# A change to a kernel

A Trainium2 kernel in Tile. Each change is traced through the code before it is run; then its result is given, and at the end why.

## The inputs

From the reference program:

~~~python
D_MODEL = 1024
BATCH = 1
SEQ = 512
DEPTH = 1
MEM_LEN = 256
EPS = 1e-6
SSD_HEADS = 16
SSD_HEAD_DIM = 64
SSD_WIDTH = SSD_HEADS * SSD_HEAD_DIM
SSD_GROUPS = 4
SSD_STATE = 128
CONV_WIDTH = 4
SSD_CHUNK = 128
CONV_CH = SSD_WIDTH + 2 * SSD_GROUPS * SSD_STATE
DA_HEADS = 8
DA_HEAD_DIM = 64
DA_V_DIM = 2 * DA_HEAD_DIM
DA_WIDTH = DA_HEADS * DA_V_DIM
Q_BLOCK = 128
NUM_BUCKETS = 32
MAX_DISTANCE = 128
IN_SIZES = (SSD_WIDTH, CONV_CH, SSD_HEADS, DA_WIDTH, DA_WIDTH, DA_WIDTH)
IN_WIDTH = SSD_WIDTH + CONV_CH + SSD_HEADS + 3 * DA_WIDTH
MIX_WIDTH = SSD_WIDTH + DA_WIDTH
CROSS_HEADS = 4
CROSS_HEAD_DIM = D_MODEL // CROSS_HEADS
D_FF = 2816
kernel_name = 'hymba_ssd_diffattn_macaron_layer'
~~~

The reference program's inputs, by name, type and shape:

~~~text
x: float32 [1, 512, 1024]
mem: float32 [1, 256, 1024]
norm_ffn1_w: float32 [1, 1024]
ffn1_w_in: float32 [1, 1024, 5632]
ffn1_w_out: float32 [1, 2816, 1024]
norm_mix_w: float32 [1, 1024]
w_in_mix: float32 [1, 1024, 6160]
conv_w: float32 [1, 4, 2048]
conv_b: float32 [1, 2048]
dt_bias: float32 [1, 16]
a_log: float32 [1, 16]
d_skip: float32 [1, 16]
ssd_norm_w: float32 [1, 1024]
lambda_q1: float32 [1, 64]
lambda_k1: float32 [1, 64]
lambda_q2: float32 [1, 64]
lambda_k2: float32 [1, 64]
subln_w: float32 [1, 128]
rel_bias: float32 [32, 8]
w_out_mix: float32 [1, 2048, 1024]
norm_cross_w: float32 [1, 1024]
norm_mem_w: float32 [1, 1024]
w_cq: float32 [1, 1024, 1024]
w_ck: float32 [1, 1024, 1024]
w_cv: float32 [1, 1024, 1024]
w_co: float32 [1, 1024, 1024]
norm_ffn2_w: float32 [1, 1024]
ffn2_w_in: float32 [1, 1024, 5632]
ffn2_w_out: float32 [1, 2816, 1024]
norm_final_w: float32 [1024]
~~~

## The kernel

This version passes the check below. Parts that the changes do not touch are left out, as marked.

~~~python
from contextlib import ExitStack, contextmanager
from itertools import chain, islice
import math
import numpy as np
import concourse.bass as bass
import concourse.tile as tile
from concourse import mybir
from concourse.masks import make_identity, make_upper_triangular
F32 = mybir.dt.float32
R32 = mybir.dt.float32r
AF = mybir.ActivationFunctionType
ALU = mybir.AluOpType
AX = mybir.AxisListType
P = 128
T = 512
D = 1024
KT = D // P
NF = 22
MEM = 256
EPS = 1e-6
NPLAIN = 6
THIRDS = ((0, 6), (6, 8), (14, 8))
NUM_BUCKETS = 32
MAX_DISTANCE = 128
RW = 640
NSLOT = 53
NHALF = 20
LEAD = 4
W = {"h0": 3.4, "hs": 3.3, "hv": 3.0, "hp": 6.75}
W |= {"g0": 8.28, "gc": 0.75, "gx": 0.92, "gb": 2.59, "gs": 0.51, "ga": 4.0, "gd": 6.9, "gy": 0.38, "gq": 11.02, "gn": 6.52}
W |= {"v": 21.8, "c0": 4.97, "cs": 3.0, "ct": 4.82}
SPLIT, AHEAD = 5, 2
MASKED = 8e30
B11, B12, B21, B22 = range(4)
LAMBDA_INIT = 0.8 - 0.6 * math.exp(-0.3 * 0)
C_FFN1, C_MIX, C_CROSS, C_MEM, C_FFN2, C_SSD = (8 * i for i in range(6))
C_CONVB = 48
C_CONVW = 64
C_SUBLN = 128
C_DSKIP = 129
NPAR = 137
class Order:
    def __init__(self):
        self.t = 0.0
        self.dense = []
        self.chains = []
    def add(self, gen):
        self.dense.append(gen)
    def spawn(self, gen, after=0.0):
        self.chains.append([self.t + after, gen])
    def step(self, c):
        try:
            c[0] = self.t + next(c[1])
        except StopIteration:
            self.chains.remove(c)
    def run(self):
        blocked = None
        while self.dense or self.chains:
            ready = [c for c in self.chains if c[0] <= self.t]
            if ready:
                self.step(ready[0])
                continue
            if blocked is not None and blocked():
                blocked = None
            if self.dense and blocked is None:
                try:
                    blocked = next(self.dense[0])
                except StopIteration:
                    self.dense.pop(0)
                continue
            c = min(self.chains, key=lambda c: c[0])
            self.t = max(self.t, c[0])
            self.step(c)
def body(tc, a, dbg=None):
    nc = tc.nc
    ctx = ExitStack()
    ctx.enter_context(tc.manual_schedule(engines={mybir.EngineType.SP, mybir.EngineType.Pool}))
    cp = ctx.enter_context(tc.tile_pool(name="cp", bufs=1))
    wp = ctx.enter_context(tc.tile_pool(name="wp", bufs=3))
    sp = ctx.enter_context(tc.tile_pool(name="sp", bufs=NSLOT))
    tiny = ctx.enter_context(tc.tile_pool(name="tiny", bufs=6))
    acc_p = ctx.enter_context(tc.tile_pool(name="accp", bufs=4, space=bass.MemoryType.PSUM))
    aux_p = ctx.enter_context(tc.tile_pool(name="auxp", bufs=4, space=bass.MemoryType.PSUM))
    dram = ctx.enter_context(tc.tile_pool(name="dram", bufs=1, space=bass.MemoryType.DRAM))
    uid = [0]
    def nm(s):
        uid[0] += 1
        return f"{s}_{uid[0]}"
    def s2(s, dt=F32, shape=(P, T)):
        if math.prod(shape[1:]) <= T // 2:
            return sp.tile(list(shape), dt, tag="s1", name=nm(s), bufs=NHALF)
        return sp.tile(list(shape), dt, tag="s2", name=nm(s))
    def s4(s):
        return sp.tile([P, 4, T // 2], F32, tag=s, name=nm(s), bufs=1)
    def small(s, n, bufs=None):
        return tiny.tile([P, n], F32, tag=s, name=nm(s), bufs=bufs)
    def acc(s, shape=(P, T)):
        return acc_p.tile(list(shape), F32, tag="acc", name=nm(s))
    def aux(s, shape=(P, T)):
        return aux_p.tile(list(shape), F32, tag="aux", name=nm(s))
    def dump(name, t):
        if dbg and name in dbg:
            nc.sync.dma_start(dbg[name], t.bitcast(F32) if t.dtype == R32 else t)
    last, start, last_sum, recent, newest, newest_mm = [], [], [], [], [], []
    V, S, G = nc.vector, nc.scalar, nc.gpsimd
    od = Order()
    def mm(out, w, x, start, stop):
        od.t += (1 if w.dtype == R32 else 4) * (x.free_size() + 8) / 2400
        newest_mm[:] = [nc.tensor.matmul(out, w, x, start=start, stop=stop).ins]
    def transpose(out, x):
        od.t += 2 * (P + 8) / 2400
        nc.tensor.transpose(out, x, ident)
    def split_into(hi, lo, src, scale=None):
        if scale is None:
            return (
                S.activation(hi, src, AF.Copy),
                V.tensor_tensor(lo, src, hi.bitcast(F32), ALU.subtract),
            )
        return (
            S.activation(hi, src, AF.Copy, scale=scale),
            V.scalar_tensor_tensor(lo, src, scale, hi.bitcast(F32), ALU.mult, ALU.subtract),
        )
    def split(s, src, scale=None, half=False, n=T):
        if half:
            both = s2(s, R32, (P, 2, T // 2))
            hi, lo = both[:, 0], both[:, 1]
        else:
            hi, lo = s2(s + "h", R32, (P, n)), s2(s + "l", R32, (P, n))
        last[:] = [i.ins for i in split_into(hi, lo, src, scale)]
        return hi, lo
    def load_w(src, n=D):
        raw = wp.tile([P, n], F32, tag="wr", name=nm("wr"), bufs=6)
        nc.sync.dma_start(raw, src)
        hi = wp.tile([P, n], R32, tag="wh", name=nm("wh"))
        lo = wp.tile([P, n], R32, tag="wl", name=nm("wl"))
        with ExitStack() as after:
            for i in start:
                after.enter_context(tc.issue_after(i))
            recent[:] = [i.ins for i in split_into(hi, lo, raw)]
        return hi, lo
    @contextmanager
    def behind(ins):
        with ExitStack() as after:
            for i in ins:
                after.enter_context(tc.issue_after(i))
            yield
    H = T // 2
    S1, S2, S3, S4 = "S1", "S2", "S3", "S4"
    def halves(t):
        return t.rearrange("p (f t) -> p f t", f=2)
    def hl(pair, sl):
        return pair[0][:, sl], pair[1][:, sl]
    def sums_of(b11, b21, b22, b12, pair=None):
        return next(r for r in sums_in_steps(b11, b21, b22, b12, pair) if r)
    def sums_in_steps(b11, b21, b22, b12, pair=None):
        s31, s24 = s2("s31"), s2("s24")
        if pair is None:
            V.tensor_tensor(s31[:, :H], b11, b21, ALU.subtract)
            V.tensor_tensor(s31[:, H:], b21, b22, ALU.subtract)
        else:
            V.tensor_tensor(halves(s31), *pair, ALU.subtract)
        raw = s31
        if pair is not None:
            s31 = split("s31", raw)
        V.tensor_tensor(s24[:, :H], raw[:, H:], b11, ALU.subtract)
        V.tensor_tensor(s24[:, H:], s24[:, :H], b12, ALU.add)
        if pair is None:
            s31 = split("s31", raw)
        yield
        s24 = split("s24", s24)
        lo, hi = slice(0, H), slice(H, T)
        yield {S3: hl(s31, lo), S1: hl(s31, hi), S2: hl(s24, lo), S4: hl(s24, hi)}
    def block_sums(k0, gain, blocks):
        fe, fo = s2("fe"), s2("fo")
        V.tensor_scalar(fe, x[k0], par[:, gain + k0 : gain + k0 + 1], None, ALU.mult)
        V.tensor_scalar(fo, x[k0 + 1], par[:, gain + k0 + 1 : gain + k0 + 2], None, ALU.mult)
        return blocks | sums_of(fe[:, :H], fe[:, H:], fo[:, H:], fo[:, :H])
    def normed_blocks(k0, c, row):
        fe, fo = s2("fe"), s2("fo")
        for k, f in ((k0, fe), (k0 + 1, fo)):
            V.scalar_tensor_tensor(f, x[k], par[:, c + k : c + k + 1], row, ALU.mult, ALU.mult)
        b11 = [s2("h11" + p_, R32, (P, H)) for p_ in "hl"]
        split_into(*b11, fe[:, :H])
        odd = split("hn", fo)
        blocks = {"11": tuple(b11), "12": hl(odd, slice(0, H)), "22": hl(odd, slice(H, T))}
        return blocks | sums_of(fe[:, :H], fe[:, H:], fo[:, H:], fo[:, :H])
    def add_product(ps, w, xs, which, first, ks=None, fs=range(2)):
        wh, wl = w
        n = len(xs)
        for f in fs:
            out = ps[:, f * H : (f + 1) * H]
            for kp in ks or range(n):
                wc = slice((f * n + kp) * P, (f * n + kp + 1) * P)
                xh, xl = xs[kp][which]
                for j, (a_, b_) in enumerate(((wh, xh), (wh, xl), (wl, xh))):
                    od.t += (H + 32) / 2400
                    newest_mm[:] = [nc.tensor.matmul(out, a_[:, wc], b_, start=first and f == 0 and kp == 0 and j == 0, stop=kp == n - 1 and j == 2, skip_group_check=True).ins]
                yield
    def raw_w(src, *more, n=D):
        raw = wp.tile([P, n], F32, tag="wr", name=nm("wr"), bufs=6)
        nc.sync.dma_start(raw, src)
        for m in more:
            last_sum[:] = [G.dma_start(raw, m, accum_op=ALU.add).ins]
        return raw
    def split_w(raw):
        hi = wp.tile([P, raw.shape[1]], R32, tag="wh", name=nm("wh"))
        lo = wp.tile([P, raw.shape[1]], R32, tag="wl", name=nm("wl"))
        newest[:] = [split_into(hi, lo, raw)[0].ins]
        return hi, lo
    def quad(xs, src, ready, fresh=False, last=False):
        b12, b11, b22, b21 = src[0], src[1], src[2], src[3]
        m1 = raw_w(b11)
        if ready:
            t, t2, m2, m7, m3 = raw_w(ready[0]), raw_w(ready[1]), raw_w(b21), raw_w(b12, b22), raw_w(b22)
            t4 = m2
        else:
            t, m3, m2, m7 = raw_w(b12, b11), raw_w(b22), raw_w(b21), raw_w(b12, b22)
            t2 = t4 = t
        a_ps = acc("qa")
        e_ps = acc("qe")
        b_ps = acc("qb")
        w1, w5 = split_w(m1), split_w(t)
        second = list(newest)
        if fresh:
            n = len(xs)
            yield from add_product(a_ps, w1, xs, "11", True, range(n - 1))
            yield from add_product(e_ps, w5, xs, S1, True, range(n - 1))
            yield from add_product(a_ps, w1, xs, "11", False, range(n - 1, n))
            with behind(second):
                S.activation(b_ps, a_ps, AF.Copy)
            yield from add_product(e_ps, w5, xs, S1, False, range(n - 1, n))
        else:
            yield from add_product(a_ps, w1, xs, "11", True)
            with behind(second):
                S.activation(b_ps, a_ps, AF.Copy)
            yield from add_product(e_ps, w5, xs, S1, True)
        p5 = s2("p5")
        S.activation(p5, e_ps, AF.Copy)
        if not ready:
            V.tensor_tensor(t2, t, m3, ALU.add)
        yield from add_product(b_ps, split_w(t2), xs, S2, False)
        if not ready:
            V.tensor_tensor(t4, t2, m2, ALU.add)
        u2 = s2("u2")
        S.activation(u2, b_ps, AF.Copy)
        V.tensor_tensor(e_ps, e_ps, u2, ALU.subtract)
        yield from add_product(a_ps, split_w(m2), xs, "12", False)
        w7 = split_w(m7)
        if ready:
            V.tensor_tensor(t4, t2, m2, ALU.add)
        yield from add_product(b_ps, w7, xs, S3, False)
        c22 = s2("c22")
        V.tensor_tensor(c22, p5, b_ps, ALU.subtract)
        w3 = split_w(m3)
        yield from add_product(e_ps, w3, xs, S4, False, fs=range(1 if last else 2))
        yield from add_product(b_ps, split_w(t4), xs, "22", False)
        if last:
            yield from add_product(e_ps, w3, xs, S4, False, fs=range(1, 2))
        yield (a_ps, b_ps), (e_ps, c22)
    def mm3(ps, w, x, first, last, wc=slice(None), xc=slice(None)):
        (wh, wl), (xh, xl) = w, x
        mm(ps, wh[:, wc], xh[:, xc], first, False)
        mm(ps, wh[:, wc], xl[:, xc], False, False)
        mm(ps, wl[:, wc], xh[:, xc], False, last)
    def proj(ps, w, xs, ks=None):
        n = len(xs)
        for k in ks or range(n):
            mm3(ps, w, xs[k], k == 0, k == n - 1, wc=slice(k * P, (k + 1) * P))
            yield
    par = cp.tile([P, NPAR], F32, name="par")
    nc.sync.dma_start(par, a["par"])
    x, wa = [], []
    x2 = [cp.tile([P, 2, T], F32, name=f"x{k}") for k in range(KT // 2)]
    for k in range(KT):
        xk = x2[k // 2][:, k % 2]
        nc.sync.dma_start(xk, a["xT"][k])
        x.append(xk)
        w = s2("wa")
        nc.sync.dma_start(w, a["f1a"][k])
        wa.append(w)
    ident = cp.tile([P, P], F32, name="ident")
    make_identity(nc, ident)
    ones = cp.tile([P, P], F32, name="ones")
    V.memset(ones, 1.0)
    ones_r = cp.tile([P, P], R32, name="ones_r")
    S.activation(ones_r, ones, AF.Copy)
    for _ in range(7):
        nc.tensor.matmul(acc("init"), ones_r, ones_r[:, None, :].to_broadcast([P, 4, P]), start=True, stop=True)
    mhalf = cp.tile([P, 4], F32, name="mhalf")
    V.memset(mhalf, -0.5)
    euler = cp.tile([P, 1], F32, name="euler")
    V.memset(euler, math.e)
    tri = cp.tile([P, P], F32, name="tri")
    make_upper_triangular(nc, tri, val=1.0)
    triq = cp.tile([P, P], F32, name="triq")
    make_upper_triangular(nc, triq, val=0.25)
    def inv_rms_cols(ps, nb, scale, eps):
        v = small("nv", nb)
        V.tensor_scalar(v, ps, scale, eps, ALU.mult, ALU.add)
        col = small("ncol", nb, bufs=6)
        G.tensor_tensor(col, v, mhalf[:, :nb], ALU.pow)
        return col
    def row_of(col, nb):
        pr = aux("nrow", (P, nb * P))
        with behind(list(newest_mm)):
            for b in range(nb):
                mm(pr[:, b * P : (b + 1) * P], col[:, b : b + 1].to_broadcast([P, P]), ident, True, True)
        return pr
    class Stat:
        def __init__(self, n_tok=T):
            self.n = n_tok
            self.acc = None
            self.row = None
        def add(self, xk):
            if self.acc is None:
                self.acc = s2("nacc", shape=(P, self.n))
                S.activation(self.acc, xk, AF.Square)
            else:
                sq = s2("nsq", shape=(P, self.n))
                S.activation(sq, xk, AF.Square)
                V.tensor_tensor(self.acc, self.acc, sq, ALU.add)
        def finish(self, apart=2.5):
            nb = self.n // P
            ps = aux("nps", (P, nb))
            for b in range(nb):
                mm(ps[:, b : b + 1], self.acc[:, b * P : (b + 1) * P], ones[:, 0:1], True, True)
            self.col = inv_rms_cols(ps, nb, 1.0 / D, EPS)
            yield apart
            pr = row_of(self.col, nb)
            self.row = s2("row", shape=(P, nb * P))
            S.activation(self.row, pr, AF.Copy)
    def make_h(k, c):
        return split("hm", x[k], par[:, c + k : c + k + 1])
    def normed(st, c, dst):
        yield from st.finish()
        hf = {}
        for k in range(KT + 1):
            if k < KT:
                hf[k] = s2("hf")
                V.scalar_tensor_tensor(hf[k], x[k], par[:, c + k : c + k + 1], st.row, ALU.mult, ALU.mult)
            if k > 0:
                dst.append(split("hn", hf.pop(k - 1)))
                yield 1.6
    def gated(pg, pu, row):
        gate = s2("gate")
        V.tensor_tensor(gate, pg, row, ALU.mult)
        S.activation(gate, gate, AF.Silu)
        if pu is not None:
            V.tensor_tensor(gate, pu, gate, ALU.mult)
        return gate
    def ffn_quads(xs, wq, st, nq, made, places, sums=None, fresh=False):
        for q in range(nq):
            for out in quad(xs, next(wq), next(sums) if sums else None, fresh and q == 0, q == nq - 1):
                if out is None:
                    yield
            gs, us = out
            gate, th = s4("gate"), s4("th")
            for i in range(2):
                z = gate[:, 2 * i : 2 * i + 2]
                if st is None:
                    S.activation(z, halves(gs[i]), AF.Silu)
                else:
                    ti = slice(i * H, (i + 1) * H)
                    V.tensor_tensor(z, halves(gs[i]), st.row[:, None, ti].to_broadcast([P, 2, H]), ALU.mult)
                    S.activation(z, z, AF.Silu)
                up = halves(us[i])
                if i == 0 and q == nq - 1:
                    for f in range(2):
                        V.scalar_tensor_tensor(th[:, 3 * f], up[:, f], 0.5, z[:, f], ALU.mult, ALU.mult)
                else:
                    V.scalar_tensor_tensor(th[:, places[i]], up, 0.5, z, ALU.mult, ALU.mult)
            made(th)
            yield
    BY_BLOCK = slice(0, None, 3), slice(1, 3)
    def block_tiles(g, n):
        def steps(th, blocks, apart):
            b11 = [s2("g11" + p_, R32, (P, H)) for p_ in "hl"]
            split_into(*b11, th[:, 0])
            blocks["11"] = tuple(b11)
            yield apart
            for sums in sums_in_steps(*(th[:, i] for i in range(4)), pair=(th[:, 0:2], th[:, 1:3])):
                blocks |= sums or {}
                yield apart
            raw = split("g", th[:, 2:4].rearrange("p a b -> p (a b)"))
            lo, hi = slice(0, H), slice(H, T)
            blocks |= {"22": hl(raw, lo), "12": hl(raw, hi)}
        def made(th):
            g.append({})
            if len(g) < n:
                od.spawn(steps(th, g[-1], 2.9), 2.9)
            else:
                for _ in steps(th, g[-1], 0.0):
                    pass
        return made
    def ffn_first(h, wa):
        ps = [acc("pa"), aux("pa"), acc("pa"), aux("pa")]
        for k in range(KT):
            for n in range(4):
                mm3(ps[n], wa[k], h[k], k == 0, k == KT - 1, wc=slice(n * P, (n + 1) * P))
            yield
        yield ps[0], ps[2]
        yield ps[1], ps[3]
    def ffn1(h, wa, on_final, at_out):
        xs, g = [], []
        wq, plain = iter(a["f1q"]), a["f1i"]
        def block_tiles_of_x():
            for n in range(KT // 2):
                xs.append(normed_blocks(2 * n, C_FFN1, st1.row))
                yield 14.0
        for made in ffn_first(h, wa):
            if made is None:
                yield
            else:
                g.append(split("g", gated(*made, st1.row)))
        row4 = s2("row4")
# ... lines 416 to 433 left out
        for ti in range(1, len(THIRDS)):
# ... lines 435 to 438 left out
            for q in range(2):
                for out in quad(g, a[f"f1o{ti}"][q], None, q == 0):
                    if out is None:
                        yield
# ... lines 443 to 450 left out
    for k in range(KT):
        h1.append(make_h(k, C_FFN1))
        wa_s.append(split("wa", wa[k]))
    start.extend(last)
    with tc.issue_after(start[0]):
        for k in range(KT):
            st1.add(x[k])
    st_mix, h = Stat(), []
    def beside(ti):
        if ti == 0:
            od.spawn(memory_norm())
        elif ti == 2:
            od.spawn(memory_prep(hm, 2.5), 10.0)
    def fin1(o):
        st_mix.add(x[o])
        if o == KT - 3:
            od.spawn(normed(st_mix, C_MIX, h), 3.0)
            od.spawn(block_sums_in_dram(), 60.0)
    od.spawn(st1.finish(), 18.0)
    od.add(ffn1(h1, wa_s, fin1, beside))
    nlam = cp.tile([P, 1], F32, name="nlam")
    wsub = cp.tile([P, 1], F32, name="wsub")
    dskh = cp.tile([P, 8], F32, name="dskh")
    rel_d = dram.tile([8, RW], F32, name="rel_d")
    rel_z = dram.tile([8, P, RW + 1], F32, name="rel_z")
    def prepare():
        lamv = cp.tile([P, 4, 64], F32, name="lamv")
        yield 0.0
        nc.sync.dma_start(lamv, a["lam"].partition_broadcast(P))
        lamp = small("lamp", 64, bufs=2)
        lsum = small("lsum", 2, bufs=1)
        for j in range(2):
            V.tensor_tensor(lamp, lamv[:, 2 * j, :], lamv[:, 2 * j + 1, :], ALU.mult)
            V.reduce_sum(lsum[:, j : j + 1], lamp, axis=AX.X)
        lexp = small("lexp", 2, bufs=1)
        G.tensor_tensor(lexp, euler[:, 0:1].to_broadcast([P, 2]), lsum, ALU.pow)
        V.tensor_tensor(nlam, lexp[:, 1:2], lexp[:, 0:1], ALU.subtract)
# ... lines 488 to 506 left out
    def bc_c(t):
        return t[:, None, :].to_broadcast([P, 4, 16])
    def flat(t):
        return t.rearrange("p a b -> p (a b)")
    def col64(s):
        return cp.tile([P, 4, 16], F32, name=s)
    cum, cdec, dend, dth = col64("cum"), col64("cdec"), col64("dend"), col64("dth")
    cum_d = dram.tile([16, T], F32, name="cum_d")
    def steps_dense():
        wdt = s2("wdt", shape=(P, KT, 16))
        nc.sync.dma_start(wdt, a["wdt"])
        wdts = s2("wdts", R32, (P, KT, 2, 16))
        S.activation(wdts[:, :, 0, :], wdt, AF.Copy)
        V.tensor_tensor(wdts[:, :, 1, :], wdt, wdts[:, :, 0, :].bitcast(F32), ALU.subtract)
        pdt = acc("pdt", (32, T))
        for k in range(KT):
            for j in range(2):
                mm(pdt, wdts[:, k].rearrange("p a b -> p (a b)"), h[k][j], k == 0 and j == 0, k == KT - 1 and j == 1)
            yield
        od.spawn(steps(pdt), 0.0)
    def steps(pdt):
# ... lines 528 to 551 left out
        dump("dt", dtr)
        ea = small("ea", 16, bufs=1)
        G.tensor_tensor(ea, euler[:, 0:1].to_broadcast([P, 16]), hb[:, 1], ALU.pow)
        V.scalar_tensor_tensor(la, dtr, -1.0, bc_c(ea), ALU.mult, ALU.mult)
# ... lines 556 to 578 left out
    def values(hg):
        if hg == 0:
            yield lambda: len(h) == KT
        ps = [acc("pv") for _ in range(4)]
        for k2 in range(KT // 2):
            wh, wl = load_w(a["wv"][hg, k2])
            for k in (2 * k2, 2 * k2 + 1):
                wc = slice((k % 2) * T, (k % 2 + 1) * T)
                for t in range(4):
                    mm3(ps[t], h[k], (wh, wl), k == 0, k == KT - 1, wc=slice(t * P, (t + 1) * P), xc=wc)
                    yield
        vs[hg] = [split("v", p) for p in ps]
    def queries_keys(hd):
        pq = acc("pq")
        yield from proj(pq, load_w(a["wq"][hd]), h)
        q = split("q", pq, -1.0)
        bias = s2("bias")
        S.dma_start(bias, bass.AP(rel_z.tensor, rel_z.offset + hd * P * (RW + 1) + P - 1, [[RW, P], [1, T]]))
        pk = acc("pk")
        yield from proj(pk, load_w(a["wk"][hd]), h)
        kq = split("k", pk)
        od.spawn(head(hd, q, kq, bias), W["h0"] + (W["v"] if hd % 4 == 0 else 0.0))
    def head(hd, q, kq, bias):
        es, w0, w1 = {}, {}, {}
        sm = [small("sm", 4) for _ in range(2)]
        def scores(i, ps):
            n = P * (i + 1)
            for j, (u, w) in enumerate(((0, 0), (0, 1), (1, 0))):
                for c in range(2):
                    pc = slice(64 * c, 64 * c + 64)
                    mm(ps[c], q[u][pc, i * P : (i + 1) * P], kq[w][pc, :n], j == 0, j == 2)
        def exps(i, ps):
            n = P * (i + 1)
            es[i] = []
            for c in range(2):
                ec = s2("ec", shape=(P, n))
                mn = small("mn", 1, bufs=8)
                V.tensor_tensor_reduce(out=ec[:, :n], in0=ps[c], in1=bias[:, T - n :], scale=0.125, scalar=3e38, op0=ALU.add, op1=ALU.min, accum_out=mn)
                S.activation(ec[:, :n], ec[:, :n], AF.Exp, bias=mn, scale=-1.0, accum_out=sm[c][:, i : i + 1])
                es[i].append(ec)
        def combine(i):
            n = P * (i + 1)
            e = es[i]
            rc = small("rc", 1)
            V.reciprocal(rc, sm[1][:, i : i + 1])
            rl = small("rl", 1)
            V.scalar_tensor_tensor(rl, sm[0][:, i : i + 1], nlam, rc, ALU.mult, ALU.mult)
            V.scalar_tensor_tensor(e[0][:, :n], e[1][:, :n], rl, e[0][:, :n], ALU.mult, ALU.add)
            e.pop()
        def turn(j):
            n = P * (4 - j)
            pt = aux("pt")
            for i in range(j, 4):
                transpose(pt[:, (i - j) * P : (i - j + 1) * P], es[i][0][:, j * P : (j + 1) * P])
            if n <= T // 2:
                both = s2("wt", R32, (P, 2, n))
                w0[j], w1[j] = both[:, 0], both[:, 1]
            else:
                w0[j], w1[j] = s2("wt", R32, (P, n)), s2("wt", R32, (P, n))
            split_into(w0[j], w1[j], pt[:, :n])
        pa, pb = ([aux("ps") for _ in range(2)] for _ in range(2))
        scores(3, pa)
# ... lines 641 to 657 left out
        es.clear()
        while hd // 4 not in vs:
            yield 1.0
        v = vs[hd // 4]
# ... lines 662 to 667 left out
        of = s2("of")
# ... lines 669 to 671 left out
        for b in range(4):
            transpose(pt[:, b * P : (b + 1) * P], of[:, b * P : (b + 1) * P])
        ss = small("ss", 4)
        junk = s2("junk", shape=(P, P))
        for b in range(4):
            S.activation(junk, pt[:, b * P : (b + 1) * P], AF.Square, accum_out=ss[:, b : b + 1])
        ev = small("ev", 4)
        V.scalar_tensor_tensor(ev, sm[0], EPS, sm[0], ALU.mult, ALU.mult)
        V.scalar_tensor_tensor(ev, ss, 1.0 / P, ev, ALU.mult, ALU.add)
        rr = small("rr", 4)
        G.tensor_tensor(rr, ev, mhalf, ALU.pow)
        on = s2("on", shape=(P, 4, P))
# ... lines 684 to 690 left out
    def out_attn(hg, o0, o1):
        yield lambda: all(y is not None for y in ya[4 * hg : 4 * hg + 4])
        heads = ya[4 * hg : 4 * hg + 4]
        for o in range(o0, o1):
            po = acc("pm")
            yield from proj(po, load_w(a["woa"][hg, o], 4 * P), heads)
            V.tensor_tensor(x[o], x[o], po, ALU.add)
        if o1 == KT:
            ya[4 * hg : 4 * hg + 4] = [None] * 4
    def silu2(src):
        th = s2("th2")
        S.activation(th, src, AF.Tanh, scale=0.5)
        V.scalar_tensor_tensor(th, th, 1.0, src, ALU.add, ALU.mult)
        return th
    def xbc_tile(n, dst):
        ps = acc("pxbc")
        yield from proj(ps, load_w(a["wxbc"][n]), h)
        y = s2("conv")
        cw = C_CONVW + 4 * n
        S.activation(y, ps, AF.Identity, bias=par[:, C_CONVB + n : C_CONVB + n + 1], scale=par[:, cw + 3 : cw + 4])
        for j in (2, 1, 0):
            d = 3 - j
            V.scalar_tensor_tensor(y[:, d:], ps[:, : T - d], par[:, cw + j : cw + j + 1], y[:, d:], ALU.mult, ALU.add)
        dst.append(silu2(y))
    ys = [None] * 8
    def group_dense(g):
        if g == 3:
            od.spawn(memory_prep(hm2, 2.0), 18.0)
        bc, xs, zs = [], [], []
        yield from xbc_tile(8 + g, bc)
        yield from xbc_tile(12 + g, bc)
        for j in range(2):
            yield from xbc_tile(2 * g + j, xs)
        od.spawn(group(g, bc[0], bc[1], xs, zs), W["g0"])
        for j in range(2):
            ps = acc("pz")
            yield from proj(ps, load_w(a["wz"][2 * g + j]), h)
            zs.append(silu2(ps))
    rows_of = {}
    def decays(g, j):
        rows_of[g, j], both = [], s4(("gate", "th")[j])
        for hh in range(2):
            r = both[:, 2 * hh : 2 * hh + 2].rearrange("p a (b c) -> p (a b) c", c=P)
            S.dma_start(r.rearrange("p a b -> p (a b)"), cum_d[4 * g + 2 * j + hh : 4 * g + 2 * j + hh + 1].to_broadcast([P, T]))
            rows_of[g, j].append(r)
    def group(g, bt, ct, xs, zs):
        hsl = slice(4 * g, 4 * g + 4)
        def by_head(t):
            return t.rearrange("p c (h e) -> p c h e", e=64)
# ... lines 740 to 781 left out
        for c in range(3):
# ... lines 783 to 785 left out
            if c == 0:
                S.activation(sc, pst, AF.Copy)
            else:
                V.tensor_tensor(
                    sc.rearrange("p (h e) -> p h e", e=64),
# ... lines 791 to 801 left out
        for j in range(2):
# ... lines 803 to 806 left out
            pf = aux("pf")
            with behind(list(newest_mm)):
                for c in range(1, 4):
                    mm(pf[:, c * P : (c + 1) * P], st[c - 1][:, j * P : (j + 1) * P], ct[:, c * P : (c + 1) * P], True, True)
# ... lines 811 to 837 left out
        rr = inv_rms_cols(pn, 4, 1.0 / (4 * 256), EPS)
        rh = small("rh", 4)
        V.tensor_scalar(rh, rr, 0.5, None, ALU.mult)
        yield W["gn"]
        pr = row_of(rh, 4)
        for j in range(2):
            n = 2 * g + j
            V.scalar_tensor_tensor(yz[j], yz[j], par[:, C_SSD + n : C_SSD + n + 1], pr, ALU.mult, ALU.mult)
            ys[n] = split("ys", yz[j])
            dump(f"ys_{n}", ys[n][0])
    st_mem = Stat(MEM)
    ck, cv = [], []
    def memory_tile(k):
        mk = s2("mem", shape=(P, MEM))
        nc.sync.dma_start(mk, a["memT"][k])
        return mk
    def memory_norm():
        mem = [memory_tile(k) for k in range(KT)]
        for mk in mem:
            yield 1.25
            with behind(recent):
                st_mem.add(mk)
        yield 3.0
        yield from st_mem.finish(42.0)
    def memory_prep(dst, apart=2.0):
        mem = [memory_tile(k) for k in range(KT)]
        for k, mk in enumerate(mem):
            with behind(recent):
                dst.append(split("hm", mk, par[:, C_MEM + k : C_MEM + k + 1], True))
            yield apart
    def memory_keys():
        pairs = []
        for n in range(0, KT, 2):
            ps = (aux, acc)[n // 4]("pck", (P, 2, MEM))
            for j in range(2):
                yield from proj(ps[:, j], load_w(a["wck"][n + j]), hm)
            pairs.append(ps)
        hm.clear()
        od.spawn(keys_apart(pairs), 1.0)
        yield lambda: len(h) == KT
    def keys_apart(pairs):
        for ps in pairs:
            kf = s2("ckf", shape=(P, 2, MEM))
            V.tensor_tensor(kf, ps, st_mem.row[:, None, :].to_broadcast([P, 2, MEM]), ALU.mult)
            hi, lo = (s2("ck", R32, (P, 2, MEM)) for _ in range(2))
            split_into(hi, lo, kf)
            ck.extend((hi[:, j], lo[:, j]) for j in range(2))
            yield 2.5
    def memory_values():
        pv = [[acc("pcv") for _ in range(2)] for _ in range(2)]
        def part(k, w, tb, n):
            mm3(pv[tb][n], hm2[k], w, k == 0, k == KT - 1, wc=slice(tb * P, (tb + 1) * P), xc=slice(n * T, (n + 1) * T))
        banks = [(tb, n) for tb in range(2) for n in range(2)]
        for k in range(KT - 2):
            w = load_w(a["wcv"][k])
            for tb, n in banks:
                part(k, w, tb, n)
                yield
        ws = [load_w(a["wcv"][k]) for k in range(KT - 2, KT)]
        for tb, n in banks:
            for j in range(2):
                part(KT - 2 + j, ws[j], tb, n)
                yield
            if n == 0:
                cv.append([])
            cv[tb].append(split("cv", pv[tb][n], st_mem.col[:, tb : tb + 1]))
        hm2.clear()
    def out_proj(src, wts, ready, update, ahead=AHEAD):
        ps = [acc("pm") for _ in range(ahead)]
        ws = [load_w(wts[o]) for o in range(ahead)]
        yield lambda: all(s is not None for s in src[:6])
        for o in range(ahead):
            yield from proj(ps[o], ws[o], src, range(6))
        yield ready
        for o in range(ahead):
            yield from proj(ps[o], ws[o], src, range(6, 8))
            update(o, ps[o])
        for o in range(ahead, KT):
            po = acc("pm")
            yield from proj(po, load_w(wts[o]), src)
            update(o, po)
    st_c, h_c = Stat(), []
    def upd_c(o, po):
        V.tensor_tensor(x[o], x[o], po, ALU.add)
        h_c.append(make_h(o, C_CROSS))
        st_c.add(x[o])
        dump(f"x2_{o}", x[o])
        if o == KT - 1:
            h.clear()
            od.spawn(st_c.finish(), 3.0)
    hm, hm2 = [], []
    od.add(memory_keys())
    od.add(queries_keys(0))
    od.add(steps_dense())
    od.add(values(0))
    for hd in range(1, 4):
        od.add(queries_keys(hd))
    od.add(group_dense(0))
    od.add(out_attn(0, 0, 8))
    od.add(queries_keys(4))
    od.add(values(1))
    for hd in range(5, 8):
        od.add(queries_keys(hd))
    od.add(group_dense(1))
    od.add(out_attn(1, 0, SPLIT))
    od.add(group_dense(2))
    od.add(group_dense(3))
    od.add(out_attn(1, SPLIT, 8))
    od.add(memory_values())
    od.add(out_proj(ys, a["wos"], lambda: all(y is not None for y in ys), upd_c))
    oc = [None] * 8
    def cross_dense(hd):
        ps = [acc("pcq") for _ in range(2)]
        for j in range(2):
            yield from proj(ps[j], load_w(a["wcq"][2 * hd + j]), h_c)
        q = []
        for j in range(2):
            qf = s2("cqf")
            V.tensor_tensor(qf, ps[j], st_c.row, ALU.mult)
            q.append(split("cq", qf, 0.0625))
        od.spawn(cross(hd, q), W["c0"])
    def cross(hd, q):
        pth = [None, None]
        es = [None, None]
        for s in range(3):
            if s < 2:
                ps = aux("pcs", (P, 2, MEM))
                for i in range(2):
                    for j in range(2):
                        qs = slice((2 * s + i) * P, (2 * s + i + 1) * P)
                        mm3(ps[:, i], q[j], ck[2 * hd + j], j == 0, j == 1, wc=qs)
                mx = small("cmx", 2)
                V.tensor_reduce(mx, ps, axis=AX.X, op=ALU.max, negate=True)
                sm = small("csm", 2)
                e = es[s] = s2("ce", shape=(P, 2, MEM))
                for i in range(2):
                    S.activation(e[:, i], ps[:, i], AF.Exp, bias=mx[:, i : i + 1], accum_out=sm[:, i : i + 1])
                rc = small("crc", 2)
                V.reciprocal(rc, sm)
                for i in range(2):
                    V.tensor_scalar(e[:, i], e[:, i], rc[:, i : i + 1], None, ALU.mult)
                yield W["cs"]
            if s > 0:
                e = es[s - 1]
                pt = aux("cpt", (P, 2, 2 * P))
                for kb in range(2):
                    for i in range(2):
                        transpose(pt[:, kb, i * P : (i + 1) * P], e[:, i, kb * P : (kb + 1) * P])
                pth[s - 1] = split("pth", pt.rearrange("p a b -> p (a b)"))
                yield W["ct"]
        for j in range(2):
            po = aux("pco")
            f = 2 * hd + j
            for i2 in range(2):
                for kb in range(2):
                    mm3(po[:, i2 * 256 : i2 * 256 + 256], cv[kb][f // 4], pth[i2], kb == 0, kb == 1, wc=slice((f % 4) * P, (f % 4 + 1) * P), xc=slice(kb * 256, kb * 256 + 256))
            oc[f] = split("oc", po)
    st_2, xs_2, half = Stat(), [], {}
    def upd_2(o, po):
        V.tensor_tensor(x[o], x[o], po, ALU.add)
        gain = par[:, C_FFN2 + o : C_FFN2 + o + 1]
        if o % 2:
            h, l = split("hm", x[o], gain)
            half["12"], half["22"] = hl((h, l), slice(0, H)), hl((h, l), slice(H, T))
            xs_2.append(block_sums(o - 1, C_FFN2, dict(half)))
        else:
            half["11"] = [s2("h11" + p_, R32, (P, H)) for p_ in "hl"]
            split_into(*half["11"], x[o][:, :H], gain)
        st_2.add(x[o])
        dump(f"x3_{o}", x[o])
        if o == 4:
            od.spawn((0.5 for _ in turn(0)), 1.0)
        if o == KT - 1:
            od.spawn(st_2.finish(8.0), 5.0)
    for hd in range(4):
        od.add(cross_dense(hd))
    od.add(out_proj(oc, a["wco"], lambda: all(y is not None for y in oc), upd_2))
    def turn(n):
        pt = [aux("pxf") for _ in range(4)]
        for j in range(4):
            for tb in range(4):
                transpose(pt[tb][:, j * P : (j + 1) * P], x[4 * n + j][:, tb * P : (tb + 1) * P])
        for tb in range(4):
            S.activation(x[4 * n + tb], pt[tb], AF.Copy)
            yield
    isum = [[dram.tile([P, D], F32, name=f"isum{g}{t}") for t in range(2)] for g in range(NF // 2)]
    wsum = [[dram.tile([P, nf // 2 * T], F32, name=f"wsum{c}{t}") for t in range(4)] for c, (_, nf) in enumerate(THIRDS)]
    def block_sums_in_dram():
        jobs = []
        for c, (f0, nf) in enumerate(THIRDS):
            gs = range(f0 // 2, (f0 + nf) // 2)
            jobs += [(isum[g][0], a["f2q"][g][0], a["f2q"][g][1]) for g in gs]
            jobs += [(isum[g][1], a["f2q"][g][2], isum[g][0]) for g in gs]
            blocks, sums = a[f"f2b{c}"], wsum[c]
# ... lines 1032 to 1043 left out
    def out_blocks(c, g, col4, ncol4, last):
# ... lines 1045 to 1047 left out
        def fetch(of, part):
            raw = wp.tile([P, (part[1] - part[0]) * T], F32, tag="wr", name=nm("wr"), bufs=6)
            nc.sync.dma_start(raw, of[:, part[0] * T : part[1] * T])
            return raw
        def weights(of, part, raw=None):
            raw = raw or fetch(of, part)
            w = raw.shape[1]
            hi = wp.tile([P, w], R32, tag="wh", name=nm("wh"))
            lo = wp.tile([P, w], R32, tag="wl", name=nm("wl"))
            split_into(hi, lo, raw)
            return hi, lo
        def some(ps, w, which, part, t, first):
            ts = slice(t * P, (t + 1) * P)
            for k in range(*part):
                (wh, wl), (gh, gl) = w, g[k][which]
                ws = slice((k - part[0]) * T, (k - part[0] + 1) * T)
                for j, (a_, b_) in enumerate(((gh, wh), (gl, wh), (gh, wl))):
                    od.t += (T + 8) / 2400
                    newest_mm[:] = [nc.tensor.matmul(ps, a_[:, ts], b_[:, ws], start=first and k == 0 and j == 0, stop=k == n - 1 and j == 2, skip_group_check=True).ins]
                yield
        def product(ps, of, which, first=False):
            for part in parts:
                w = weights(of, part)
                for t in range(2):
                    yield from some(ps[t], w, which, part, t, first)
        def update(tb, half_, src, sign=1, done=True):
            col = (col4 if sign > 0 else ncol4)[:, tb : tb + 1]
            V.scalar_tensor_tensor(x[4 * half_ + tb], src, col, x[4 * half_ + tb], ALU.mult, ALU.add)
            if last is not None and done:
                last[0](tb, half_)
        bank = [acc, aux]
        a_ps = [bank[t]("oa") for t in range(2)]
        e_ps = [bank[t]("oe") for t in range(2)]
        b_ps = [bank[t]("ob") for t in range(2)]
        if c == 0:
            nc.tensor.matmul(b_ps[1], ones_r, ones_r[:, None, :].to_broadcast([P, 4, P]), start=True, stop=True)
        sums = wsum[c]
        both = [product(a_ps, blocks[B11], "11", True), product(e_ps, sums[0], S1, True)]
        for _ in parts:
            for m in both:
# ... lines 1088 to 1093 left out
        for t in range(2):
            S.activation(b_ps[t], a_ps[t], AF.Copy)
        for t in range(2):
            update(t + 2, 1, e_ps[t], 1, False)
        yield from product(b_ps, sums[2], S2)
        for t in range(2):
            u2.append(s2("u2"))
            S.activation(u2[t], b_ps[t], AF.Copy)
            V.tensor_tensor(e_ps[t], e_ps[t], u2[t], ALU.subtract)
        yield from product(a_ps, blocks[B21], "12")
        for t in range(2):
            update(t, 0, a_ps[t])
        yield from product(b_ps, sums[1], S3)
        for t in range(2):
            update(t + 2, 1, b_ps[t], -1)
        if last is None:
            yield from product(e_ps, blocks[B22], S4)
            for t in range(2):
                update(t, 1, e_ps[t])
            yield from product(b_ps, sums[3], "22")
            for t in range(2):
                update(t + 2, 0, b_ps[t])
            return
        with tc.manual_schedule(engines={mybir.EngineType.DVE, mybir.EngineType.Activation}):
            yield from at_last(parts, blocks, sums, e_ps, b_ps, fetch, weights, some, update, last[1])
    def at_last(parts, blocks, sums, e_ps, b_ps, fetch, weights, some, update, store):
        first, second = parts
        s4, t4 = ([fetch(of, part) for part in parts] for of in (blocks[B22], sums[3]))
        ws = [weights(None, part, raw) for part, raw in zip(parts, s4)]
        wt = [weights(None, first, t4[0])]
        for w, part in zip(ws, parts):
            yield from some(e_ps[0], w, S4, part, 0, False)
        update(0, 1, e_ps[0])
        yield from some(e_ps[1], ws[0], S4, first, 1, False)
        wt.append(weights(None, second, t4[1]))
        yield from some(e_ps[1], ws[1], S4, second, 1, False)
        update(1, 1, e_ps[1])
        store(0)
        for t in range(2):
            for w, part in zip(wt, parts):
                yield from some(b_ps[t], w, "22", part, t, False)
            update(2 + t, 0, b_ps[t])
            store(1 + t)
        store(3)
    def ffn2():
# ... lines 1139 to 1141 left out
        def norm(tb, n):
            xt, ss, junk = x[4 * n + tb], small("fss", 1), s2("junk")
            S.activation(junk, xt, AF.Square, accum_out=ss)
            v = small("fv", 1, bufs=6)
            if tb not in sq:
                V.tensor_scalar(v, ss, 1.0 / D, EPS, ALU.mult, ALU.add)
            else:
                V.scalar_tensor_tensor(v, ss, 1.0 / D, sq[tb], ALU.mult, ALU.add)
            V.tensor_tensor(xt, xt, gain[n], ALU.mult)
            if tb not in sq:
                sq[tb] = v
                return
            root[tb] = small("frr", 1)
            G.tensor_tensor(root[tb], v, mhalf[:, 0:1], ALU.pow)
        def store(tb):
            rr = root[tb]
            S.activation(x[tb], x[tb], AF.Copy, scale=rr)
            V.tensor_scalar(x[4 + tb], x[4 + tb], rr, None, ALU.mult)
            nc.sync.dma_start(a["out"][tb][:, T:], x[4 + tb])
            (nc.sync if tb < 3 else S).dma_start(a["out"][tb][:, :T], x[tb])
        for c, (_, nf) in enumerate(THIRDS):
            g = []
            yield from ffn_quads(xs_2, wq, st_2, nf // 2, block_tiles(g, nf // 2), BY_BLOCK, in_sums, c == 0)
            if c == 0:
                col4 = small("col4", 4, bufs=1)
                ncol4 = small("ncol4", 4, bufs=1)
                V.tensor_copy(col4, st_2.col)
                V.tensor_scalar(ncol4, st_2.col, -1.0, None, ALU.mult)
            at_end = c == len(THIRDS) - 1
            if at_end:
                for n in range(2):
                    gain.append(s2("gain"))
                    G.dma_start(gain[n], a["final"][n].partition_broadcast(P))
            yield from out_blocks(c, g, col4, ncol4, (norm, store) if at_end else None)
    od.add(turn(1))
    od.add(ffn2())
    od.run()
    ctx.close()
def rel_buckets():
    n = np.arange(T - 1, -1, -1)
    max_exact = NUM_BUCKETS // 2
    nf = np.maximum(n, 1).astype(np.float32)
    large = max_exact + (
        np.log(nf / np.float32(max_exact)) / np.float32(math.log(MAX_DISTANCE / max_exact)) * np.float32(NUM_BUCKETS - max_exact)
    ).astype(np.int32)
    bucket = np.where(n < max_exact, n, np.minimum(large, NUM_BUCKETS - 1))
    return (np.arange(NUM_BUCKETS)[:, None] == bucket[None, :]).astype(np.float32)
def layout(i):
    def tiles(w):
        k, n = w.shape
        return np.ascontiguousarray(w.reshape(k // P, P, n // P, P).transpose(2, 1, 0, 3).reshape(n // P, P, k))
    def cols(v):
        return v.reshape(-1, P).T
# ... lines 1195 to 1197 left out
    for n, s in (("1", "ffn1"), ("2", "ffn2")):
        wi = tiles(i[f"{s}_w_in"][0]).reshape(2 * NF, P, KT // 2, 2, P)
        f0 = NPLAIN if n == "1" else 0
        quads = [
            np.stack([wi[u + f : u + f + 2, :, :, k].transpose(1, 0, 2, 3).reshape(P, D) for k in range(2) for u in (NF, 0)])
# ... lines 1203 to 1208 left out
        for t, (f0, nf) in enumerate(THIRDS):
# ... lines 1210 to 1212 left out
            elif n == "1":
# ... lines 1214 to 1216 left out
                )
            else:
                part = part.reshape(nf // 2, 2, P, 2, T).transpose(1, 3, 2, 0, 4)
                d[f"f2b{t}"] = np.ascontiguousarray(part).reshape(4, P, nf // 2 * T)
# ... lines 1221 to 1248 left out
def kernel(**inputs):
    import concourse.bacc as bacc
    from concourse.bass_utils import run_bass_kernel_spmd
    nc = bacc.Bacc("TRN2", target_bir_lowering=False, num_devices=1)
    arrays, aps = {}, {}
    for name, v in layout({k: np.asarray(v) for k, v in inputs.items()}).items():
        arrays[f"in_{name}"] = v
        aps[name] = nc.dram_tensor(f"in_{name}", v.shape, mybir.dt.from_np(v.dtype), kind="ExternalInput").ap()
    aps["out"] = nc.dram_tensor("out", (4, P, D), F32, kind="ExternalOutput").ap()
    with tile.TileContext(nc) as tc:
        body(tc, aps)
    r = run_bass_kernel_spmd(nc, [arrays], core_ids=[0])
    return r.results[0]["out"].reshape(1, T, D)
~~~

## The check

Each version is built for the chip and then run in the instruction-level simulator with its race detector on. The run must end, and the outputs must be finite and agree with the reference within bounds. A version can fail by a data race, a semaphore race, a deadlock, NaN or inf, wrong values, a read of memory that it has not written, or a refusal by the build. The simulator fills memory that was never written with NaN and refuses most reads of bytes that still belong to an earlier tile. Tile gives a tile its slot at its first write; tiles of one tag take their slots in the order in which the code first writes them, while other ready work may be reordered; a deadlock over slots is found when the kernel is built.

## Change 1, to the kernel above

~~~diff
--- before.py
+++ after.py
@@ -926,7 +926,20 @@
             h.clear()
             od.spawn(st_c.finish(), 3.0)
     hm, hm2 = [], []
+    held = []
+    def hold():
+        for _ in range(8):
+            t = s2("held")
+            V.memset(t[:, 0:1], 0.0)
+            held.append(t)
+        yield
+    def drop():
+        jj = small("jj", 1)
+        for t in held:
+            V.tensor_tensor(jj, t[:, 0:1], ys[5][0].bitcast(F32)[:, 0:1], ALU.add)
+        yield
     od.add(memory_keys())
+    od.add(hold())
     od.add(queries_keys(0))
     od.add(steps_dense())
     od.add(values(0))
@@ -943,6 +956,7 @@
     od.add(group_dense(2))
     od.add(group_dense(3))
     od.add(out_attn(1, SPLIT, 8))
+    od.add(drop())
     od.add(memory_values())
     od.add(out_proj(ys, a["wos"], lambda: all(y is not None for y in ys), upd_c))
     oc = [None] * 8
~~~

### Trace

1. Hunk one, after `hm, hm2 = [], []`: adds list `held`, generator `hold` (eight `s2("held")` tiles, one column memset on VectorE), generator `drop` (a `small("jj", 1)` tile, eight VectorE adds of a held column with a column of `ys[5][0]`), and `od.add(hold())` after `memory_keys()`. Hunk two: `od.add(drop())` between `out_attn(1, SPLIT, 8)` and `memory_values()`. Touched: SBUF tag `s2` of pool `sp`, new tag `jj` of pool `tiny`. No PSUM bank, DRAM tensor or hand-written semaphore is touched.

2. Operands of the new instructions. `s2("held")` has shape (128, 512); `math.prod(shape[1:])` is 512, above `T // 2` = 256, so it takes tag `s2` with `NSLOT = 53` slots, not the `s1` tag. `V.memset(t[:, 0:1], 0.0)` writes column 0, and `drop` reads only `t[:, 0:1]`, so no unwritten byte is read. The add takes two F32 [128, 1] SBUF inputs, both starting at partition 0; the Trainium skill warns of VectorE inputs that start in different quadrants, which is not the case here. The operands are legal.

3. Space. The `s2` slots exist already, so the held tiles add no bytes. `jj` adds a few small slots (six of one float, before padding), a small growth. No sum is needed.

4. Does `ys[5]` exist when `drop` runs? `ys = [None] * 8`, and `ys[n] = split("ys", yz[j])` at the end of `group(2, ...)` fills index 5. The group is spawned after four projections in `group_dense(2)`. Then come two z projections, six projections of `group_dense(3)` and three outputs of `out_attn`. One projection over eight k is 24 matmuls of 520/2400 = 0.217, about 5.2; an `out_attn` output has 12, about 2.6. That gives about 8 × 5.2 + 3 × 2.6 = 49, plus whatever the chains add to `od.t`. The group's waits start with `W["g0"]` = 8.28 and include 6.9, 11.02, 6.52 and 4.0 among others; the yields between are partly left out. The number of repeated waits is not printed, so the time fits plausibly but is not proved. If it were late, `ys[5][0]` would be a subscript of None during tracing. This stays a minor possibility.

5. How long do the eight slots stay taken? The first write is the memset in `hold`, traced once `memory_keys` has ended, which itself yields `lambda: len(h) == KT`. The last accessor is the add in `drop`, which also needs `ys[5][0]`, a result of group 2. So in this whole stretch the other `s2` tiles have 53 − 8 = 45 slots. The release cannot come earlier, since it depends on all accessors and the adds need the end of group 2.

6. Question: do the other tiles ever need more than 45 while group 2 is unfinished? Take the start of `group_dense(3)`, at the first `y = s2("conv")` of `xbc_tile(8 + 3, bc)`. Live tiles of tag `s2` by printed lines:
   - `h`: eight pairs from `split("hn", ...)`, both parts (128, 512), so 16. They are read by every projection of `group_dense(3)` still ahead.
   - `ck`: `keys_apart` makes `hi, lo` of (P, 2, MEM), 512 elements, four times: 8 tiles, read only in `cross`, long after.
   - `ya[4:8]`: `out_attn(1, 0, SPLIT)` has done o = 0..4; o = 5..7 come after `group_dense(3)`. The line that fills `ya` is left out; the use as `heads` in `proj`, unpacked by `mm3` into high and low over all 512 columns, points to a pair per head, 8 tiles.
   - `ys[0..3]` of groups 0 and 1: four pairs, 8, read only in `out_proj`.
   Sum: 16 + 8 + 8 + 8 = 40.

7. Group 2 comes on top. `od.spawn(group(...), W["g0"])` fires after its four xbc tiles, and two z projections of about 5.2 each follow. At the first projection of group 3 the chain is only slightly past its 8.28 wait, so its `bc[0], bc[1]`, two `xs` and two `zs` are mostly live: each is the `th2` of `silu2`, full size, up to 6. The body is partly left out, so early release of one or two is not excluded; but its own working tiles and the `yz` tiles take slots too. Total without hold: about 46, plus `conv` and `th2` of group 3 as they arrive: bt, ct, xs, xs, with more.

8. With hold: 46 + 8 = 54 against 53, already before group 3's own tiles. Later it gets tighter: bt, ct, two xs and zs of group 3 add up to 6, and `memory_prep(hm2, 2.0)`, spawned with 18.0, adds eight `split("hm", ..., True)` tiles of (P, 2, 256), full `s2` slots, read only by `memory_values` after `drop`. Even if group 2 had freed all its inputs and kept just two ys pairs, the sum is 40 + 4 + 6 + 8 = 58 with h whole, or about 42 once h is gone; the held 8 bring those to 66 and 50.

9. Could running ahead rescue it, by finishing h's readers before the conv gets its slot? The z and xbc projections each take a bank of `acc`, `bufs=4`, and a bank is freed only by the reader that writes `conv` or the `silu2` tile. At the first xbc of group 3 five more projections follow, so TensorE cannot run past them all. The h slots then wait on banks, the banks on `conv`, and `conv` on a slot.

10. Could group 2 run ahead and let `drop` release? Tiles of one tag are first written in code order. Group 2's later tiles, its `ys` splits included, stand in the code after group 3's first `conv`. They cannot take slots before it. `drop` needs `ys[5]`, so the held slots wait on tiles queued behind the very tile that waits for a slot: a closed cycle.

11. An earlier squeeze points the same way: with heads 4 to 7 running, `h` 16, `ck` 8, `vs[1]` 8, `ys[0..1]` 4 and up to 8 of `ya` make 44 before any q, k, bias (5 per head), wide `ec` or `wt` tile. Eight held bring it to 52, and one head's five exceed 53.

12. Weighing. The memset, add and new names are legal; no unordered access appears, since Tile orders the reads. The possible None in step 4 is only a timing margin. The slot cycle follows from the counts in steps 6 to 11, with some counts resting on lines partly left out, but with a wide margin. The forecast is a deadlock over the `s2` slots, found when the kernel is built.

Verdict before the run: it deadlocks (chance of passing: 5 in 100).

### Result

The version deadlocked.

~~~text
DeadlockException: Deadlock detected!
Tile gate_1495_7503 (needed by I-7504, InstDMACopy from kernel.py::734) is waiting for a slot of tag 'gate' of pool 'sp' (bufs=1); all of that tag's slots are held by gate_1104_5907.
Tile th_1511_7581 (needed by I-7582, InstDMACopy from kernel.py::734) is waiting for a slot of tag 'th' of pool 'sp' (bufs=1); all of that tag's slots are held by th_1120_5986.
Tile ec_1305_6726 (needed by I-6728, InstCustomDveAnt from kernel.py::616) is waiting for a slot of tag 's2' of pool 'sp' (bufs=53); all of that tag's slots are held by bias_1257_6567, ck_723_4387, ck_724_4388, ck_726_4405, ck_727_4406, ck_736_4436, ck_737_4437, ck_739_4454, ck_740_4455, ec_1303_6722, held_710_4356, held_711_4358, held_712_4360, held_713_4362, held_714_4364, held_715_4366, held_716_4368, held_717_4370, hnh_671_4142, hnh_674_4157, hnh_680_4184, hnh_683_4205, hnh_690_4233, hnh_696_4260, hnh_699_4281, hnh_705_4307, hnl_672_4143, hnl_675_4158, hnl_681_4185, hnl_684_4206, hnl_691_4 [cut]
Tile ps_1302_6715 (needed by I-6758, InstMatmult from kernel.py::109) is waiting for a slot of tag 'aux' of pool 'auxp' (bufs=4); all of that tag's slots are held by pot_1310_6743, ps_1300_6713, ps_1301_6714, pt_1307_6730.
Tile pxbc_1354_6903 (needed by I-6910, InstMatmult from kernel.py::109) is waiting for a slot of tag 'acc' of pool 'accp' (bufs=4); all of that tag's slots are held by pk_1334_6830, pq_1288_6674, ps_1313_6755, ps_1314_6756.
Tile wh_1435_7202 (needed by I-7204, InstActivation from kernel.py::116) is waiting for a slot of tag 'wh' of pool 'wp' (bufs=3); all of that tag's slots are held by wh_1356_6906, wh_1399_7064, wh_1421_7141.
Tile wr_1498_7518 (needed by I-7519, InstDMACopy from kernel.py::133) is waiting for a slot of tag 'wr' of pool 'wp' (bufs=6); all of that tag's slots are held by wr_1434_7200, wr_1445_7265, wr_1456_7317, wr_1475_7408, wr_1485_7442, wr_1489_7462.
[cut]
~~~

## Why change 1 failed

Another version passed the same check. Against the failing version (the hunks that bear on the fault; 4 others are left out):

~~~diff
--- before.py
+++ after.py
@@ -926,20 +931,7 @@
             h.clear()
             od.spawn(st_c.finish(), 3.0)
     hm, hm2 = [], []
-    held = []
-    def hold():
-        for _ in range(8):
-            t = s2("held")
-            V.memset(t[:, 0:1], 0.0)
-            held.append(t)
-        yield
-    def drop():
-        jj = small("jj", 1)
-        for t in held:
-            V.tensor_tensor(jj, t[:, 0:1], ys[5][0].bitcast(F32)[:, 0:1], ALU.add)
-        yield
     od.add(memory_keys())
-    od.add(hold())
     od.add(queries_keys(0))
     od.add(steps_dense())
     od.add(values(0))
@@ -956,7 +948,6 @@
     od.add(group_dense(2))
     od.add(group_dense(3))
     od.add(out_attn(1, SPLIT, 8))
-    od.add(drop())
     od.add(memory_values())
     od.add(out_proj(ys, a["wos"], lambda: all(y is not None for y in ys), upd_c))
     oc = [None] * 8
~~~

The rule is slot lifetime in Tile: tiles of a tag take slots in the order the code first writes them, and a slot returns only after the tile's last accessor.

`hold()` takes eight `s2` slots. Their last accessor is the add in `drop()`, which reads `ys[5][0]`, a product of group 2. Between them the kernel has 53 − 8 = 45 slots.

The message shows all 53 taken. The uncut part names held_710 to held_717, eight `ck`, eight `hnh`, the first `hnl`, bias_1257 and ec_1303. The next tile in order, ec_1305, gets none, so scores ps_1300 likely go unread. It keeps one of four `aux` slots, and ps_1302 waits.

The waiting pxbc_1354 is likely the PSUM tile of group 1's first xbc projection, so group 2 and `drop()` lie behind ec_1305. The held slots wait on `drop()`, `drop()` on group 2, and group 2 on ec_1305. The `gate`, `th`, `acc`, `wh` and `wr` lines are likely consequences.

The hunks deleting `hold`, `drop` and their two `od.add` calls end every held lifetime and return the eight slots. That cures the cycle.

On a chip. The build stops while the instructions are being ordered, so no program exists and nothing reaches a chip.

The trace in hindsight. The forecast reached the real cause. Steps 5 and 10 decided it: slots held until `ys[5]`, whose producers queue behind the blocked tile.

Steps 6 to 10 worked at group 3's `conv`, so step 10 closed its cycle around the wrong blocked tile. The message stops earlier, at ec_1305 of a head, with pxbc_1354 still waiting, and step 11 had the right place.

Step 8, "Even if group 2 had freed all its inputs", sums "58 with h whole" without the held tiles. That exceeds 53, yet the kernel without them passes, so 58 cannot be a live count. It was not tested against the code.

Step 4's doubt about `ys[5]` being None is settled, since tracing got as far as ordering. The counts for group and head rested partly on left-out lines.

To carry over. When a change keeps tiles of a shared tag alive until a late result, subtract them from the slot count and check whether the producers of that result need slots queued behind tiles that must wait. Test the same count without the change: if it already exceeds the slots, it is not a live count.
